# Placement of the Vector engine's wait on its own combine results between expert items

A Trainium2 kernel in raw Bass, reviewed for correctness before it was run.

## The reference

~~~python
import math
import jax, jax.numpy as jnp
from jax import lax
import numpy as np
D_MODEL = 1024
BATCH = 1
SEQ = 256
DEPTH = 2
CHUNK = 64
HEAD_DIM = 64
N_HEADS = D_MODEL // HEAD_DIM
N_SB_HEADS = N_HEADS // 2
N_RET_HEADS = N_HEADS - N_SB_HEADS
D_SB = N_SB_HEADS * HEAD_DIM
D_RET = N_RET_HEADS * HEAD_DIM
D_IN_EVEN = 3 * D_SB + 4 * D_RET
SB_BLOCK = 128
N_C_HEADS = N_HEADS
LEFT_CHUNKS = 8
BAND = (LEFT_CHUNKS + 1) * CHUNK
MAX_REL = 4 * CHUNK
D_FF_DENSE = 256 * (-(-(8 * D_MODEL // 3) // 256))
D_FF_EXPERT = 7 * D_MODEL // 2
N_EXPERTS = 8
TOP_K = 2
ROPE_BASE = 10000.0
LN_EPS = 1e-5
N_EVEN = (DEPTH + 1) // 2
N_ODD = DEPTH // 2
DEEPNORM_ALPHA = (2 * DEPTH) ** 0.25
DEEPNORM_BETA = (8 * DEPTH) ** -0.25
kernel_name = "hybrid_stickbreak_retention_chunkattn_moe"
def layer_norm(x, g, b):
    xf = x.astype(jnp.float32)
    mu = jnp.mean(xf, axis=-1, keepdims=True)
    var = jnp.mean(jnp.square(xf - mu), axis=-1, keepdims=True)
    return ((xf - mu) * lax.rsqrt(var + LN_EPS) * g + b).astype(x.dtype)
def rotary(x, pos):
    half = HEAD_DIM // 2
    inv_freq = ROPE_BASE ** (-jnp.arange(half, dtype=jnp.float32) / half)
    ang = pos.astype(jnp.float32)[:, None] * inv_freq[None, :]
    cos = jnp.cos(ang)[None, :, None, :]
    sin = jnp.sin(ang)[None, :, None, :]
    x1, x2 = x[..., :half], x[..., half:]
    return jnp.concatenate([x1 * cos - x2 * sin, x1 * sin + x2 * cos], axis=-1)
def stick_breaking(q, k, v):
    S = q.shape[2]
    scale = HEAD_DIM ** -0.5
    outs = []
    for blk in range(S // SB_BLOCK):
        t0 = blk * SB_BLOCK
        t1 = t0 + SB_BLOCK
        z = jnp.einsum('bhqd,bhkd->bhqk', q[:, :, t0:t1], k[:, :, :t1]) * scale
        valid = jnp.arange(t1)[None, :] < (t0 + jnp.arange(SB_BLOCK))[:, None]
        log_1m = jnp.where(valid, jax.nn.log_sigmoid(-z), 0.0)
        suffix = lax.cumsum(log_1m, axis=3, reverse=True) - log_1m
        w = jnp.where(valid, jnp.exp(jax.nn.log_sigmoid(z) + suffix), 0.0)
        outs.append(jnp.einsum('bhqk,bhkd->bhqd', w, v[:, :, :t1]))
    return jnp.concatenate(outs, axis=2)
def retention(q, k, v):
    B, S, H, d = q.shape
    n_chunks = S // CHUNK
    gamma = 1.0 - 2.0 ** (-5.0 - jnp.arange(H, dtype=jnp.float32))
    log_g = jnp.log(gamma)
    i = jnp.arange(CHUNK, dtype=jnp.float32)
    diff = i[:, None] - i[None, :]
    decay_in = jnp.where(diff >= 0, jnp.exp(log_g[:, None, None] * jnp.maximum(diff, 0.0)), 0.0)
    decay_q = jnp.exp(log_g[:, None] * (i + 1.0))[..., None]
    decay_k = jnp.exp(log_g[:, None] * (CHUNK - 1.0 - i))[..., None]
    decay_c = jnp.exp(log_g * CHUNK)[:, None, None]
    def to_chunks(t):
        return t.reshape(B, n_chunks, CHUNK, H, d).transpose(1, 0, 3, 2, 4)
    def step(state, inp):
        qc, kc, vc = inp
        inner = jnp.einsum('bhid,bhjd->bhij', qc, kc) * decay_in
        out = (jnp.einsum('bhij,bhjd->bhid', inner, vc)
               + jnp.einsum('bhid,bhde->bhie', qc, state) * decay_q)
        state = state * decay_c + jnp.einsum('bhjd,bhje->bhde', kc * decay_k, vc)
        return state, out
    state0 = jnp.zeros((B, H, d, d), jnp.float32)
    _, o = lax.scan(step, state0, (to_chunks(q), to_chunks(k), to_chunks(v)))
    return o.transpose(1, 0, 3, 2, 4).reshape(B, S, H, d)
def chunk_attention(q, k, v, bias_table):
    B, S, H, d = q.shape
    n_chunks = S // CHUNK
    pad = LEFT_CHUNKS * CHUNK
    scale = HEAD_DIM ** -0.5
    k_pad = jnp.pad(k, ((0, 0), (pad, 0), (0, 0), (0, 0)))
    v_pad = jnp.pad(v, ((0, 0), (pad, 0), (0, 0), (0, 0)))
    rel = jnp.arange(CHUNK)[:, None] + pad - jnp.arange(BAND)[None, :]
    rel_idx = jnp.clip(rel, -MAX_REL, MAX_REL) + MAX_REL
    bias = bias_table[:, rel_idx].astype(jnp.float32)
    def one_chunk(c):
        start = c * CHUNK
        q_c = lax.dynamic_slice_in_dim(q, start, CHUNK, axis=1)
        k_b = lax.dynamic_slice_in_dim(k_pad, start, BAND, axis=1)
        v_b = lax.dynamic_slice_in_dim(v_pad, start, BAND, axis=1)
        s = jnp.einsum('bqhd,bkhd->bhqk', q_c, k_b).astype(jnp.float32) * scale + bias
        key_pos = start - pad + jnp.arange(BAND)
        s = jnp.where((key_pos >= 0)[None, None, None, :], s, -jnp.inf)
        p = jax.nn.softmax(s, axis=-1)
        return jnp.einsum('bhqk,bkhd->bqhd', p.astype(v.dtype), v_b)
    o = lax.map(one_chunk, jnp.arange(n_chunks))
    return o.transpose(1, 0, 2, 3, 4).reshape(B, S, H * d)
def even_mixer(x, w_in, ret_gn_g, w_out):
    B, S, _ = x.shape
    h = x @ w_in
    splits = [D_SB, 2 * D_SB, 3 * D_SB, 3 * D_SB + D_RET, 3 * D_SB + 2 * D_RET, 3 * D_SB + 3 * D_RET]
    q_sb, k_sb, v_sb, q_r, k_r, v_r, g_r = jnp.split(h, splits, axis=-1)
    def sb_heads(t):
        return t.reshape(B, S, N_SB_HEADS, HEAD_DIM).transpose(0, 2, 1, 3).astype(jnp.float32)
    o_sb = stick_breaking(sb_heads(q_sb), sb_heads(k_sb), sb_heads(v_sb))
    o_sb = o_sb.transpose(0, 2, 1, 3).reshape(B, S, D_SB)
    def ret_heads(t):
        return t.reshape(B, S, N_RET_HEADS, HEAD_DIM).astype(jnp.float32)
    pos = jnp.arange(S)
    qr = rotary(ret_heads(q_r), pos) * HEAD_DIM ** -0.5
    kr = rotary(ret_heads(k_r), pos)
    o_r = retention(qr, kr, ret_heads(v_r))
    mu = jnp.mean(o_r, axis=-1, keepdims=True)
    var = jnp.mean(jnp.square(o_r - mu), axis=-1, keepdims=True)
    o_r = ((o_r - mu) * lax.rsqrt(var + LN_EPS)).reshape(B, S, D_RET) * ret_gn_g
    o_r = jax.nn.silu(g_r.astype(jnp.float32)) * o_r
    o = jnp.concatenate([o_sb, o_r], axis=-1).astype(x.dtype)
    return o @ w_out
def odd_mixer(x, w_qkv, rel_bias, w_out):
    B, S, _ = x.shape
    q, k, v = jnp.split(x @ w_qkv, 3, axis=-1)
    shp = (B, S, N_C_HEADS, HEAD_DIM)
    o = chunk_attention(q.reshape(shp), k.reshape(shp), v.reshape(shp), rel_bias)
    return o.astype(x.dtype) @ w_out
def swiglu(x, w_gate, w_up, w_down):
    return (jax.nn.silu(x @ w_gate) * (x @ w_up)) @ w_down
def moe_swiglu(x, w_router, b_router, w_gate, w_up, w_down):
    B, S, D = x.shape
    xt = x.reshape(B * S, D)
    logits = xt.astype(jnp.float32) @ w_router.astype(jnp.float32) + b_router.astype(jnp.float32)
    top_val, top_idx = lax.top_k(logits, TOP_K)
    gates = jax.nn.softmax(top_val, axis=-1)
    combine = jnp.sum(jax.nn.one_hot(top_idx, N_EXPERTS, dtype=jnp.float32) * gates[..., None], axis=1)
    y = jnp.zeros((B * S, D), jnp.float32)
    for e in range(N_EXPERTS):
        h = jax.nn.silu(xt @ w_gate[e]) * (xt @ w_up[e])
        y = y + combine[:, e:e + 1] * (h @ w_down[e]).astype(jnp.float32)
    return y.astype(x.dtype).reshape(B, S, D)
def setup_inputs(seed: int = 0) -> dict:
    key = jax.random.key(seed)
    ks = jax.random.split(key, 24)
    def nrm(k, shape, scale):
        return jax.random.normal(k, shape, jnp.float32) * scale
    d = D_MODEL
    beta = DEEPNORM_BETA
    return {
        'x': nrm(ks[0], (BATCH, SEQ, d), 1.0),
        'even_ln1_g': 1.0 + nrm(ks[1], (N_EVEN, d), 0.02),
        'even_ln1_b': nrm(ks[2], (N_EVEN, d), 0.02),
        'even_w_in': nrm(ks[3], (N_EVEN, d, D_IN_EVEN), d ** -0.5),
        'even_ret_gn_g': 1.0 + nrm(ks[4], (N_EVEN, D_RET), 0.02),
        'even_w_out': nrm(ks[5], (N_EVEN, d, d), d ** -0.5 * beta),
        'even_ln2_g': 1.0 + nrm(ks[6], (N_EVEN, d), 0.02),
        'even_ln2_b': nrm(ks[7], (N_EVEN, d), 0.02),
        'even_w_gate': nrm(ks[8], (N_EVEN, d, D_FF_DENSE), d ** -0.5),
        'even_w_up': nrm(ks[9], (N_EVEN, d, D_FF_DENSE), d ** -0.5),
        'even_w_down': nrm(ks[10], (N_EVEN, D_FF_DENSE, d), D_FF_DENSE ** -0.5 * beta),
        'odd_ln1_g': 1.0 + nrm(ks[11], (N_ODD, d), 0.02),
        'odd_ln1_b': nrm(ks[12], (N_ODD, d), 0.02),
        'odd_w_qkv': nrm(ks[13], (N_ODD, d, 3 * d), d ** -0.5),
        'odd_rel_bias': nrm(ks[14], (N_ODD, N_C_HEADS, 2 * MAX_REL + 1), 0.5),
        'odd_w_out': nrm(ks[15], (N_ODD, d, d), d ** -0.5 * beta),
        'odd_ln2_g': 1.0 + nrm(ks[16], (N_ODD, d), 0.02),
        'odd_ln2_b': nrm(ks[17], (N_ODD, d), 0.02),
        'odd_w_router': nrm(ks[18], (N_ODD, d, N_EXPERTS), d ** -0.5),
        'odd_b_router': nrm(ks[19], (N_ODD, N_EXPERTS), 0.01),
        'odd_w_gate': nrm(ks[20], (N_ODD, N_EXPERTS, d, D_FF_EXPERT), d ** -0.5),
        'odd_w_up': nrm(ks[21], (N_ODD, N_EXPERTS, d, D_FF_EXPERT), d ** -0.5),
        'odd_w_down': nrm(ks[22], (N_ODD, N_EXPERTS, D_FF_EXPERT, d), D_FF_EXPERT ** -0.5 * beta),
    }
def reference(x, even_ln1_g, even_ln1_b, even_w_in, even_ret_gn_g, even_w_out,
              even_ln2_g, even_ln2_b, even_w_gate, even_w_up, even_w_down,
              odd_ln1_g, odd_ln1_b, odd_w_qkv, odd_rel_bias, odd_w_out,
              odd_ln2_g, odd_ln2_b, odd_w_router, odd_b_router,
              odd_w_gate, odd_w_up, odd_w_down):
    alpha = DEEPNORM_ALPHA
    for layer in range(DEPTH):
        i = layer // 2
        if layer % 2 == 0:
            mix = even_mixer(x, even_w_in[i], even_ret_gn_g[i], even_w_out[i])
            x = layer_norm(alpha * x + mix, even_ln1_g[i], even_ln1_b[i])
            ffn = swiglu(x, even_w_gate[i], even_w_up[i], even_w_down[i])
            x = layer_norm(alpha * x + ffn, even_ln2_g[i], even_ln2_b[i])
        else:
            mix = odd_mixer(x, odd_w_qkv[i], odd_rel_bias[i], odd_w_out[i])
            x = layer_norm(alpha * x + mix, odd_ln1_g[i], odd_ln1_b[i])
            ffn = moe_swiglu(x, odd_w_router[i], odd_b_router[i],
                             odd_w_gate[i], odd_w_up[i], odd_w_down[i])
            x = layer_norm(alpha * x + ffn, odd_ln2_g[i], odd_ln2_b[i])
    return x
_drawn_inputs = setup_inputs
def setup_inputs(seed=0):
    import zlib
    import numpy as np
    out = dict(_drawn_inputs(seed))
    spreads = {}
    factors = {'even_ret_gn_g': 20.936, 'odd_ln2_g': 8.153, 'odd_ln2_b': 8.214, 'odd_b_router': 6.632}
    for name, (base, spread) in spreads.items():
        noise = np.random.default_rng([zlib.crc32(name.encode()), seed]).standard_normal(out[name].shape)
        drawn = base * np.exp(spread * noise) if base else spread * noise
        out[name] = __import__('jax').numpy.asarray(drawn.astype(out[name].dtype))
    for name, factor in factors.items():
        out[name] = (out[name] * factor).astype(out[name].dtype)
    return out
~~~

## The kernel before

This version passed the check below.

Parts that the change does not touch are left out, as marked.

~~~python
from contextlib import ExitStack
import concourse.bass as bass
import numpy as np
from concourse import mybir
F32 = mybir.dt.float32
F32R = mybir.dt.float32r
I32 = mybir.dt.int32
ALU = mybir.AluOpType
ACT = mybir.ActivationFunctionType
AX = mybir.AxisListType.X
P = 128
D = 1024
T = 256
TT = T // P
KC = D // P
HD = 64
CHUNK = 64
N_SB = 8
N_RET = 8
N_C = 16
F_DENSE = 2816
F_EXP = 3584
N_EXP = 8
MAX_REL = 256
ALPHA = 4.0 ** 0.25
EPS = 1e-5
UC = 2048
RAW = 6
SPLIT = 3
MASKED = -1e30
IN_BLOCKS = 7
OUT_UNITS = 4
FF_BLOCKS = F_DENSE // 256
DOWN_UNITS = F_DENSE // 256
QKV_BLOCKS = 6
U_IN = 0
U_OUT = U_IN + 2 * IN_BLOCKS
U_FF = U_OUT + OUT_UNITS
U_DOWN = U_FF + 2 * FF_BLOCKS
U_QKV = U_DOWN + DOWN_UNITS
U_OUT2 = U_QKV + 2 * QKV_BLOCKS
U_MOE = U_OUT2 + OUT_UNITS
E_BLOCKS = F_EXP // 512
ITEM_UNITS = 6 * E_BLOCKS
MAX_SECOND = (2 * T) // (P + 1)
# ... lines 46 to 53 left out
def trunk_kernel(nc, x, xT, ln_g, ln_b, w_in, gn_g, w_out, w_gate, w_up, w_down, w_qkv, bias_win,
                 w_out2, w_router, b_router, e_gate, e_up, e_down, tables, consts, out):
    ctx = ExitStack()
    with ctx:
        def sem(name):
            return ctx.enter_context(nc.semaphore(name))
        def sb(stack, name, shape, dt=F32):
            return stack.enter_context(nc.sbuf_tensor(name, shape, dt))
# ... lines 62 to 139 left out
        ps = ctx.enter_context(nc.psum_tensor("ps", [P, 8, 512], F32))
# ... lines 141 to 233 left out
        scattered = sem("scattered")
        combined = sem("combined")
        stored = sem("stored")
        dense = []
# ... lines 238 to 266 left out
        def _(sp):
# ... lines 268 to 289 left out
            sp.wait_ge(routed, 1)
            n_second = sp.value_load(second[0:1, 0:1], min_val=0, max_val=MAX_SECOND)
            with sp.Fori(0, MAX_SECOND) as s:
                with sp.If(n_second > s):
                    e = sp.value_load(second[0:1, bass.ds(s + 1, 1)], min_val=0, max_val=N_EXP - 1)
                    load_item(s + N_EXP, e)
# ... lines 296 to 366 left out
        def _(pe):
# ... lines 368 to 607 left out
            def run_item(item):
# ... lines 609 to 680 left out
                for t in range(TT):
                    for h in range(2):
# ... lines 683 to 687 left out
                        m.then_inc(scattered, 1)
                pe.wait_ge(combined, item * 4 + 4)
            with pe.Fori(0, N_EXP) as item:
                run_item(item)
            pe.wait_ge(routed, 1)
            n_second = pe.value_load(second[0:1, 0:1], min_val=0, max_val=MAX_SECOND)
            with pe.Fori(0, MAX_SECOND) as s:
                with pe.If(n_second > s):
                    run_item(s + N_EXP)
        @block.scalar
        def _(act):
# ... lines 699 to 872 left out
            act.wait_ge(routed, 1)
            n_second = act.value_load(second[0:1, 0:1], min_val=0, max_val=MAX_SECOND)
            with act.Fori(0, MAX_SECOND) as s:
                with act.If(n_second > s):
                    run_item(s + N_EXP, False, False)
            norm(3)
        @block.vector
        def _(dve):
# ... lines 881 to 904 left out
            def heads(v):
                return v.rearrange("p (h d) -> p h d", d=HD)
            def per_head(v):
                return v.unsqueeze(2).broadcast_to((P, N_RET, HD))
            dve.wait_ge(ret_pv, 4)
            for t in range(TT):
                dve.tensor_reduce(gn_s[:, 0, t, :], heads(bank(6 + t)), AX, ALU.add).then_inc(gn_step, 1)
                dve.wait_ge(gn_step, 2 * t + 1)
                dve.scalar_tensor_tensor(out=heads(ret_o[:, t, :]), in0=per_head(gn_s[:, 0, t, :]),
                                         scalar=-1.0 / HD, in1=heads(bank(6 + t)), op0=ALU.mult,
                                         op1=ALU.add).then_inc(gn_step, 1)
            for t in range(TT):
                dve.wait_ge(gn_sq, t + 1)
                dve.tensor_reduce(gn_s[:, 1, t, :], heads(ret_sq[:, t, :]), AX, ALU.add).then_inc(gn_step, 1)
            dve.wait_ge(aux_landed[3], 16)
            n = 4 + TT
            for t in range(TT):
                dve.wait_ge(gn_std, t + 1)
                dve.reciprocal(gn_s[:, 0, t, :], gn_s[:, 2, t, :]).then_inc(gn_step, 1)
                n += 1
                dve.wait_ge(gn_step, n)
                dve.tensor_tensor(heads(ret_o[:, t, :]), heads(ret_o[:, t, :]), per_head(gn_s[:, 0, t, :]),
                                  ALU.mult).then_inc(gn_step, 1)
                n += 1
                dve.wait_ge(gn_step, n)
                dve.tensor_tensor(ret_o[:, t, :], ret_o[:, t, :], gn_row, ALU.mult).then_inc(gn_step, 1)
                n += 1
                dve.wait_ge(gn_step, n)
                dve.tensor_tensor(ret_o[:, t, :], ret_o[:, t, :], tokm[:, t, 4, :], ALU.mult).then_inc(ret_out, 1)
            for j in range(2):
                dve.wait_ge(oT_hi_ready, 4 + j + 1)
                c = slice(4 + 2 * j, 6 + 2 * j)
                rest(oT_lo[:, c, :].rearrange("p a t -> p (a t)"), bank(j),
                     oT_hi[:, c, :].rearrange("p a t -> p (a t)"), oT_lo_ready)
            for k in range(OUT_UNITS):
                rest_unit(U_OUT + k + SPLIT)
            def norm(n, branch):
                if branch:
                    dve.wait_ge(branch_done[n], 1)
                    for t in range(TT):
                        for h in range(2):
                            s = x_tok[:, t, h * 512:(h + 1) * 512]
                            if n == 0 and t == 0 and h == 0:
                                dve.wait_ge(aux_landed[0], 16)
                            dve.scalar_tensor_tensor(out=s, in0=s, scalar=ALPHA, in1=bank(4 + 2 * t + h),
                                                     op0=ALU.mult, op1=ALU.add).then_inc(ln_res, 1)
                    dve.wait_ge(ln_res, 4 * (n + 1))
                k = 4 * n
                for t in range(TT):
                    dve.tensor_reduce(small[:, 1 + t:2 + t], x_tok[:, t, :], AX, ALU.add).then_inc(ln_sum, 1)
                for t in range(TT):
                    dve.wait_ge(ln_sum, TT * n + t + 1)
                    dve.tensor_scalar(small[:, 4 + t:5 + t], small[:, 1 + t:2 + t], -1.0 / D, None,
                                      ALU.mult).then_inc(ln_step, 1)
                for t in range(TT):
                    dve.wait_ge(ln_std, TT * n + t + 1)
                    dve.reciprocal(small[:, 10 + t:11 + t], small[:, 8 + t:9 + t]).then_inc(ln_step, 1)
                dve.wait_ge(aux_landed[2], 32 * (n + 1))
                for t in range(TT):
                    dve.wait_ge(ln_step, k + 2 + t + 1)
                    dve.tensor_scalar(x_tok[:, t, :], x_tok[:, t, :], small[:, 4 + t:5 + t], small[:, 10 + t:11 + t],
                                      ALU.add, ALU.mult).then_inc(ln_sc, 1)
                    dve.wait_ge(ln_sc, 2 * (TT * n + t) + 1)
                    dve.tensor_tensor(x_tok[:, t, :], x_tok[:, t, :], norm_gb[:, 0, :], ALU.mult).then_inc(ln_sc, 1)
                    dve.wait_ge(ln_sc, 2 * (TT * n + t) + 2)
                    dve.tensor_tensor(x_tok[:, t, :], x_tok[:, t, :], norm_gb[:, 1, :], ALU.add).then_inc(ln_done, 1)
            def split_xT(n):
                for j in range(4):
                    dve.wait_ge(xT_hi_ready, 4 * (n + 1) + j + 1)
                    c = slice(2 * j, 2 * j + 2)
                    rest(xT_lo[:, c, :].rearrange("p a t -> p (a t)"), bank(j),
                         xT_hi[:, c, :].rearrange("p a t -> p (a t)"), xT_lo_ready)
            norm(0, True)
            split_xT(0)
            def ff_lo(b):
                dve.wait_ge(hT_hi_ready, b + 1)
                c = slice(2 * b, 2 * b + 2)
                rest(hT_lo[:, c, :].rearrange("p a t -> p (a t)"), ff_h[:, b % 2, :],
                     hT_hi[:, c, :].rearrange("p a t -> p (a t)"), hT_lo_ready)
            for b in range(FF_BLOCKS):
                rest_unit(U_FF + 2 * b + SPLIT)
                if b >= 1:
                    ff_lo(b - 1)
                dve.wait_ge(ff_silu, b + 1)
                dve.wait_ge(ff_done, 2 * b + 2)
                dve.tensor_tensor(ff_h[:, b % 2, :], ff_g[:, b % 2, :], bank(2 * (b % 2) + 1),
                                  ALU.mult).then_inc(ff_prod, 1)
                rest_unit(U_FF + 2 * b + 1 + SPLIT)
            ff_lo(FF_BLOCKS - 1)
            for k in range(DOWN_UNITS):
                rest_unit(U_DOWN + k + SPLIT)
            norm(1, True)
            split_xT(1)
            for u in range(U_QKV, U_OUT2):
                rest_unit(u + SPLIT)
            def c_lo(p):
                dve.wait_ge(c_oT_hi, p + 1)
                rest(oT_lo[:, p, :], bank(4 + p % 2)[:, 0:T], oT_hi[:, p, :], c_oT_lo)
            dve.wait_ge(aux_landed[4], 16)
            for p in range(N_C // 2):
                b0 = 2 * (p % 2)
                dve.wait_ge(c_scored, p + 1)
                if p >= 2:
                    dve.wait_ge(c_exped, 4 * (p - 1))
                bias = c_bias[:, 2 * p:2 * p + 2, :]
                dve.scalar_tensor_tensor(out=c_s[:, p % 2, :, 0:P], in0=ps[:, b0:b0 + 2, 0:P], scalar=HD ** -0.5,
                                         in1=bias[:, :, P:T], op0=ALU.mult, op1=ALU.add).then_inc(c_biased, 1)
                dve.scalar_tensor_tensor(out=c_s[:, p % 2, :, P:P + T], in0=ps[:, b0:b0 + 2, P:P + T],
                                         scalar=HD ** -0.5, in1=bias, op0=ALU.mult, op1=ALU.add).then_inc(c_biased, 1)
                dve.wait_ge(c_masked, 2 * (p + 1))
                dve.tensor_reduce(c_max[:, p, :, 0], c_s[:, p % 2, :, 0:P], AX, ALU.max,
                                  negate=True).then_inc(c_maxed, 1)
                dve.tensor_reduce(c_max[:, p, :, 1], c_s[:, p % 2, :, P:P + T], AX, ALU.max,
                                  negate=True).then_inc(c_maxed, 1)
                if p >= 1:
                    c_lo(p - 2) if p >= 2 else None
                dve.wait_ge(c_exped, 4 * (p + 1))
                dve.reciprocal(c_inv[:, p], c_sum[:, p]).then_inc(c_recip, 1)
                dve.wait_ge(c_recip, p + 1)
                for h in range(2):
                    for t, s in ((0, slice(0, P)), (1, slice(P, P + T))):
                        dve.tensor_scalar(c_p[:, p % 2, h, s], c_p[:, p % 2, h, s], c_inv[:, p, h, t:t + 1], None,
                                          ALU.mult).then_inc(c_normed, 1)
            c_lo(N_C // 2 - 2)
            c_lo(N_C // 2 - 1)
            for k in range(OUT_UNITS):
                rest_unit(U_OUT2 + k + SPLIT)
            norm(2, True)
            for t in range(TT):
                dve.wait_ge(xk_hi_ready, t + 1)
                rest(xk_lo[:, t, :], x_tok[:, t, :], xk_hi[:, t, :], xk_lo_ready)
            dve.wait_ge(wr_split, 1)
            rest(wr_lo[:, :, :], wr[:, :, :], wr_hi[:, :, :], wr_split)
            split_xT(2)
            done = [4]
            def step(i):
                i.then_inc(r_step, 1)
                done[0] += 1
                dve.wait_ge(r_step, done[0])
            dve.wait_ge(x_turned, 12)
            for t in range(TT):
                dve.wait_ge(xk_lo_ready, t + 1)
                dve.tensor_scalar(x_tok[:, t, :], x_tok[:, t, :], ALPHA, None, ALU.mult).then_inc(x_scaled, 1)
            dve.wait_ge(logits_done, 1)
            dve.wait_ge(aux_landed[6], 16)
            dve.wait_ge(r_step, 4)
            step(dve.tensor_tensor(logit[:, :, :], bank(4)[:, 0:TT * N_EXP].rearrange("p (t e) -> p t e", t=TT),
                                   br[:, :].unsqueeze(1).broadcast_to((P, TT, N_EXP)), ALU.add))
            step(dve.tensor_reduce(top[:, 0, :], logit[:, :, :], AX, ALU.max, negate=True))
            step(dve.tensor_copy(top[:, 1, :], top[:, 0, :]))
            for t in range(TT):
                lj = logit[:, t, :].unsqueeze(1).broadcast_to((P, N_EXP, N_EXP))
                le = logit[:, t, :].unsqueeze(2).broadcast_to((P, N_EXP, N_EXP))
                step(dve.tensor_tensor(gt[:, t], lj, le, ALU.is_gt))
                step(dve.tensor_tensor(eq[:, t], lj, le, ALU.is_equal))
                step(dve.tensor_tensor(eq[:, t], eq[:, t], tri8[:, 0], ALU.mult))
                step(dve.tensor_tensor(gt[:, t], gt[:, t], eq[:, t], ALU.add))
                step(dve.tensor_reduce(rank[:, t, :], gt[:, t], AX, ALU.add))
            dve.tensor_scalar(picked[:, :, :], rank[:, :, :], 2.0, None, ALU.is_lt).then_inc(picked_ready, 1)
            dve.wait_ge(picked_ready, 1)
            dve.wait_ge(r_exp, 2)
            step(dve.tensor_tensor(ex[:, :, :], ex[:, :, :], picked[:, :, :], ALU.mult))
            step(dve.tensor_reduce(top[:, 2, :], ex[:, :, :], AX, ALU.add))
            step(dve.reciprocal(top[:, 3, :], top[:, 2, :]))
            for t in range(TT):
                step(dve.tensor_scalar(route[:, :, 1, t], ex[:, t, :], top[:, 3, t:t + 1], None, ALU.mult))
            dve.wait_ge(slots_done, 1)
            c5 = bank(5)
            step(dve.tensor_copy(over[:, 0, :], c5[:, 16:24]))
            step(dve.tensor_tensor(over[:, 1, :], over[:, 0, :], c5[:, 24:32], ALU.add))
            step(dve.scalar_tensor_tensor(out=rank[:, 0, :], in0=c5[:, 0:8], scalar=1.0, in1=picked[:, 0, :],
                                          op0=ALU.add, op1=ALU.mult))
            step(dve.tensor_tensor(rank[:, 1, :], c5[:, 8:16], over[:, 0, :], ALU.subtract))
            step(dve.scalar_tensor_tensor(out=rank[:, 1, :], in0=rank[:, 1, :], scalar=1.0, in1=picked[:, 1, :],
                                          op0=ALU.add, op1=ALU.mult))
            for t in range(TT):
                step(dve.tensor_scalar(route[:, :, 0, t], rank[:, t, :], -1.0, None, ALU.add))
            step(dve.tensor_scalar(over[:, 2, :], over[:, 1, :], -float(P), None, ALU.is_lt))
            step(dve.tensor_tensor(gt[:, 0], over[:, 2, :].unsqueeze(1).broadcast_to((P, N_EXP, N_EXP)),
                                   tri8[:, 1], ALU.mult))
            step(dve.tensor_reduce(over[:, 3, :], gt[:, 0], AX, ALU.add))
            step(dve.tensor_reduce(second_f[:, 0:1], over[:, 2, :], AX, ALU.add))
            for s in range(MAX_SECOND):
                step(dve.scalar_tensor_tensor(out=over[:, 0, :], in0=over[:, 3, :], scalar=float(s + 1),
                                              in1=over[:, 2, :], op0=ALU.is_equal, op1=ALU.mult))
                step(dve.tensor_tensor(over[:, 0, :], over[:, 0, :], num8[:, :], ALU.mult))
                step(dve.tensor_reduce(second_f[:, s + 1:s + 2], over[:, 0, :], AX, ALU.add))
            dve.tensor_copy(second[:, :], second_f[:, :]).then_inc(routed, 1)
            def item_rest(item, j):
                u = U_MOE + j
                dve.wait_ge(hi_ready, item * ITEM_UNITS + (u + 1))
                dve.tensor_tensor(w_lo[:, u % SPLIT, :], raw[:, u % RAW, :], w_hi[:, u % SPLIT, :].bitcast(F32),
                                  ALU.subtract).then_inc(lo_ready, 1)
            def run_item(item, e, slots, carried, carries):
                blocks = item * E_BLOCKS
                def used(j):
                    if j + SPLIT < ITEM_UNITS:
                        item_rest(item, j + SPLIT)
                    elif carries:
                        item_rest(item + 1, j + SPLIT - ITEM_UNITS)
                dve.tensor_copy(cur[:, :, :], route[:, bass.ds(e, 1), :, :].rearrange("p a b t -> p (a b) t")).then_inc(pick_ready, 1)
                dve.wait_ge(pick_ready, item * 3 + 1)
                for t in range(TT):
                    m = dve.tensor_scalar(pick[:, t, :], slots, cur[:, 0, t:t + 1], None, ALU.is_equal)
                m.then_inc(pick_ready, 1)
                for t in range(TT):
                    m = dve.tensor_scalar(pick_r[:, t, :], slots, cur[:, 0, t:t + 1], None, ALU.is_equal)
                m.then_inc(pick_ready, 1)
                for h in range(2):
                    dve.wait_ge(gathered, item * 4 + (2 + h + 1))
                    dve.tensor_copy(g_lo[:, 4 * h:4 * h + 4, :].rearrange("p a t -> p (a t)"),
                                    bank(2 + h)).then_inc(g_lo_ready, 1)
                if not carried:
                    for j in range(SPLIT):
                        item_rest(item, j)
                j = 0
                for b in range(E_BLOCKS + 1):
                    if b < E_BLOCKS:
                        used(j)
                        used(j + 1)
                        j += 2
                    if b >= 1:
                        dve.wait_ge(mT_hi_ready, blocks + b)
                        rest(mT_lo[:, (b - 1) % 2].rearrange("p a t -> p (a t)"), bank(6 + (b - 1) % 2),
                             mT_hi[:, (b - 1) % 2].rearrange("p a t -> p (a t)"), mT_lo_ready)
                    if b < E_BLOCKS:
                        used(j)
                        used(j + 1)
                        j += 2
                        dve.wait_ge(m_silu, blocks + (b + 1))
                        dve.wait_ge(up_done, blocks + (b + 1))
                        dve.tensor_tensor(m_h[:, b % 2, :], m_g[:, b % 2, :], bank(2 * (b % 2) + 1),
                                          ALU.mult).then_inc(m_prod, 1)
                    if b >= 1:
                        used(j)
                        used(j + 1)
                        j += 2
                for h in range(2):
                    dve.wait_ge(y_hi_ready, item * 2 + (h + 1))
                    rest(y_lo[:, h * 512:(h + 1) * 512], bank(4 + h), y_hi[:, h * 512:(h + 1) * 512], y_lo_ready)
                for t in range(TT):
                    for h in range(2):
                        dve.wait_ge(scattered, item * 4 + (2 * t + h + 1))
                        s = x_tok[:, t, h * 512:(h + 1) * 512]
                        dve.scalar_tensor_tensor(out=s, in0=bank(2 * t + h), scalar=cur[:, 1, t:t + 1], in1=s,
                                                 op0=ALU.mult, op1=ALU.add).then_inc(combined, 1)
                dve.wait_ge(combined, item * 4 + 4)
            dve.wait_ge(x_scaled, 2)
            with dve.Fori(0, N_EXP - 1) as item:
                run_item(item, item, slots0, True, True)
            run_item(N_EXP - 1, N_EXP - 1, slots0, True, False)
            dve.wait_ge(routed, 1)
            n_second = dve.value_load(second[0:1, 0:1], min_val=0, max_val=MAX_SECOND)
            with dve.Fori(0, MAX_SECOND) as s:
                with dve.If(n_second > s):
                    e = dve.value_load(second[0:1, bass.ds(s + 1, 1)], min_val=0, max_val=N_EXP - 1)
                    run_item(s + N_EXP, e, slots1, False, False)
            norm(3, False)
def constants():
    r, c = np.arange(P)[:, None], np.arange(P)[None, :]
    full = np.ones((P, P))
    parts = [r == c, -1.0 * (r >= c), -full, r < c, full * c, full * (c + P)]
    return np.stack([np.asarray(a, np.float32) for a in parts], axis=1)
def rotation_tables():
    half = HD // 2
    pos = np.arange(T, dtype=np.float64)
    ang = pos[:, None] * 10000.0 ** (-np.arange(half, dtype=np.float64) / half)[None, :]
    gamma = 1.0 - 2.0 ** (-5.0 - np.arange(N_RET, dtype=np.float64))
    grow = gamma[None, :] ** pos[:, None]
    q, k = (grow * HD ** -0.5)[:, :, None], (1.0 / grow)[:, :, None]
    cos, sin = np.cos(ang)[:, None, :], np.sin(ang)[:, None, :]
    tab = np.stack([q * cos, q * sin, k * cos, k * sin], axis=1).reshape(T, 4, N_RET * half)
    return np.ascontiguousarray(tab.reshape(TT, P, 4, 256).transpose(1, 0, 2, 3).astype(np.float32))
def kernel(**inputs):
    import concourse.bacc as bacc
    from concourse.bass_utils import run_bass_kernel_spmd as run
    a = {k: np.asarray(v) for k, v in inputs.items()}
    x = a["x"].reshape(T, D)
    at = MAX_REL + P + np.arange(P)[:, None] - np.arange(T)[None, :]
    arrays = {
        "x": x, "xT": x.T,
        "ln_g": np.concatenate([a["even_ln1_g"], a["even_ln2_g"], a["odd_ln1_g"], a["odd_ln2_g"]]),
        "ln_b": np.concatenate([a["even_ln1_b"], a["even_ln2_b"], a["odd_ln1_b"], a["odd_ln2_b"]]),
        "w_in": a["even_w_in"][0], "gn_g": a["even_ret_gn_g"], "w_out": a["even_w_out"][0],
        "w_gate": a["even_w_gate"][0], "w_up": a["even_w_up"][0], "w_down": a["even_w_down"][0],
        "w_qkv": a["odd_w_qkv"][0], "bias_win": a["odd_rel_bias"][0][:, at].transpose(1, 0, 2),
        "w_out2": a["odd_w_out"][0], "w_router": a["odd_w_router"][0], "b_router": a["odd_b_router"],
        "e_gate": a["odd_w_gate"][0], "e_up": a["odd_w_up"][0], "e_down": a["odd_w_down"][0],
        "tables": rotation_tables(), "consts": constants(),
    }
    nc = bacc.Bacc("TRN2", target_bir_lowering=False, num_devices=1)
    arrays = {k: np.ascontiguousarray(v) for k, v in arrays.items()}
    args = [nc.dram_tensor(k, v.shape, F32, kind="ExternalInput").ap() for k, v in arrays.items()]
    out = nc.dram_tensor("out", (T, D), F32, kind="ExternalOutput").ap()
    trunk_kernel(nc, *args, out)
    return run(nc, [arrays], core_ids=[0]).results[0]["out"].reshape(1, T, D)
~~~

## The change

The Vector engine adds each expert item's output into `x_tok` with four `scalar_tensor_tensor` instructions that count up `combined`. Instead of waiting for those four at the end of every item, the engine now waits at the head of the next item, just before `cur` is overwritten. The loop's back edge and register work can then overlap the tail of the combine. One wait after both loops, computed from `n_second`, covers the last item before the final layer norm reads `x_tok`.

~~~diff
--- before.py
+++ after.py
@@ -1101,8 +1101,9 @@
                     if j + SPLIT < ITEM_UNITS:
                         item_rest(item, j + SPLIT)
                     elif carries:
                         item_rest(item + 1, j + SPLIT - ITEM_UNITS)
+                dve.wait_ge(combined, item * 4)
                 dve.tensor_copy(cur[:, :, :], route[:, bass.ds(e, 1), :, :].rearrange("p a b t -> p (a b) t")).then_inc(pick_ready, 1)
                 dve.wait_ge(pick_ready, item * 3 + 1)
                 for t in range(TT):
                     m = dve.tensor_scalar(pick[:, t, :], slots, cur[:, 0, t:t + 1], None, ALU.is_equal)
@@ -1147,9 +1148,8 @@
                         dve.wait_ge(scattered, item * 4 + (2 * t + h + 1))
                         s = x_tok[:, t, h * 512:(h + 1) * 512]
                         dve.scalar_tensor_tensor(out=s, in0=bank(2 * t + h), scalar=cur[:, 1, t:t + 1], in1=s,
                                                  op0=ALU.mult, op1=ALU.add).then_inc(combined, 1)
-                dve.wait_ge(combined, item * 4 + 4)
             dve.wait_ge(x_scaled, 2)
             with dve.Fori(0, N_EXP - 1) as item:
                 run_item(item, item, slots0, True, True)
             run_item(N_EXP - 1, N_EXP - 1, slots0, True, False)
@@ -1158,8 +1158,9 @@
             with dve.Fori(0, MAX_SECOND) as s:
                 with dve.If(n_second > s):
                     e = dve.value_load(second[0:1, bass.ds(s + 1, 1)], min_val=0, max_val=N_EXP - 1)
                     run_item(s + N_EXP, e, slots1, False, False)
+            dve.wait_ge(combined, n_second * 4 + N_EXP * 4)
             norm(3, False)
 def constants():
     r, c = np.arange(P)[:, None], np.arange(P)[None, :]
     full = np.ones((P, P))
~~~

## The check

The check is the build for the chip, then a run in the instruction-level simulator with its race detector on. The run must end, and the outputs must be finite and agree with the reference within bounds. The ways it can end:

A. it passes
B. a data race: two accesses to the same memory (SBUF, PSUM or DRAM) that nothing orders, a PSUM bank conflict among them
C. a semaphore race: a wait that different increments can meet, or an increment or clear that is not ordered with a wait and can change what the wait sees
D. deadlock or hang: instructions wait on each other for ever, whether the build finds the cycle, the simulator stops, or the run times out
E. NaN or inf turns up in an output or on the way
F. wrong values: finite, but they differ from the reference by more than the check allows
G. a read of memory that was never written or still holds another tile's data, or an access out of bounds
H. the build refuses the kernel: no space, an operand or instruction that the hardware rules do not allow, or a check of the builder such as low-precision accumulation
I. the chip stops the program with an error

## The review, before the run

**What the old wait ordered.** `combined` is raised only by the Vector engine, four times per item. The end-of-item wait protected three things:
- `cur`, read as the scalar `cur[:, 1, t:t + 1]` and rewritten by the next item's `tensor_copy(cur...)`;
- `x_tok`, read and written by every item's combine;
- the first read of `x_tok` in `norm(3, False)`.

The Trainium skill, "VectorE: DVE Perf Modes", says the pipeline drain does not make a same-engine read-after-write safe, so each of these still needs a semaphore.

**Counts over the first loop.** Item i leaves `combined` at 4(i+1), and the new wait at the head of item i asks for `item * 4`.
- Item 0 asks for 0 and passes at once. No earlier combine exists, and the scaling of `x_tok` is covered by `dve.wait_ge(x_scaled, 2)`.
- Items 1 to 6 ask for 4 to 24.
- The peeled item `N_EXP - 1` asks for 28, which the seven loop items have produced.

**Counts over the second loop.** `MAX_SECOND` is 512 // 129 = 3. The branch `n_second > s` is taken for s = 0 up to n_second − 1 with no gaps. Item s+8 asks for 32 + 4s: 32, 36, 40. Each equals the full count of the preceding items. A trip not taken neither waits nor increments.

**After the loops.** `n_second * 4 + N_EXP * 4` gives 32, 36, 40 or 44, exactly the total raised. With n_second = 0 it still waits for item 7. Nothing overshoots, so there is no hang on this count.

**Accesses between the old and new wait positions.** In the first loop only the back edge lies between. After item 7 there are `wait_ge(routed, 1)` and the load of `second`. In the second loop there is also the load of `e`. These read `second`, written long before under `routed`, and touch neither `cur` nor `x_tok`. No vector instruction slipped across.

**cur.** The new wait stands before `dve.tensor_copy(cur...)`, so the last combine's scalar read is complete first. The following `wait_ge(pick_ready, item * 3 + 1)` is unchanged.

**x_tok.** The next item's combine follows its head wait. `norm(3, False)` has no branch wait, so the post-loop wait is its only guard, and it is present. The Scalar engine's part of `norm(3)` is not shown. Its only input change would come through `ln_sum` and `ln_step`, which are still raised after that wait.

**PSUM banks 0–3.** The combine reads `bank(2 * t + h)`. The Tensor engine keeps its own `pe.wait_ge(combined, item * 4 + 4)` before reusing them, and that line is untouched.

**Semaphore ordering.** Increments of `combined` for item i+1 require `scattered` of item i+1. The Tensor engine raises that only after passing its wait on item i. Only one engine increments, and the waits ask for the exact settled count, so no other increment can satisfy them. `pick_ready` is still raised after the previous combine is known complete, so engines that depend on it gain no earlier start.

**Build.** `item * 4` has the form of waits already in use. `n_second` already has to live through the second loop, because `n_second > s` is tested on each trip. Using it once more afterwards extends its life slightly. `e` from the same kind of load already serves in `bass.ds(e, 1)`, so arithmetic on a loaded value should be accepted.

**Shapes, dtypes and numerics.** Nothing changes in operands, order of additions or uninitialised state.

**Least trusted place.** `dve.wait_ge(combined, n_second * 4 + N_EXP * 4)` is the only wait in the shown code built from a loaded value rather than a loop index. A wrong count there would hang or expose `x_tok`, but the arithmetic closes for all four values of `n_second`.

A 94%, B 2%, C 1%, D 1%, E 0%, F 0%, G 0%, H 2%, I 0%.

Forecast: A.

## The result

The version passed the check.

## An earlier try

An earlier version of this change failed with a data race:

~~~text
RaceCondition: Single-core race (core 0)
READ(x_tok) without proper synchronization with prior op WRITE(x_tok) which is DVE instruction #855, but this READ is only synchronized with DVE instructions through #854.
Prior Instruction I-8028 : DVE TensorScalarPtr wait:S[scattered]>=29 out=[dt.float32@x_tok_set:[[2048, 128], [1, 512]]] in=[dt.float32@ps_set:[[4096, 128], [1, 512]], dt.float32@cur_set+2:[[4, 128], [1, 1]], dt.float32@x_tok_set:[[2048, 128], [1, 512]]] op0=AluOpType.mult reverse0=False op1=AluOpType.add reverse1=False apply_transpose=False is_tensor_scalar_addr=False is_scalar_tensor_tensor=True is_tensor_tensor_scan=False negate_second_output=False  update:S[combined]++1
Current Instruction I-8343 : DVE TensorReduce out=[dt.float32@small_set+1:[[64, 128], [1, 1]]] in=[dt.float32@x_tok_set:[[2048, 128], [1, 1024]]] op=AluOpType.add axis=AxisListType.X  update:S[ln_sum]++1
~~~

From that version to this one:

~~~diff
--- before.py
+++ after.py
@@ -1153,18 +1153,19 @@
             with dve.Fori(0, N_EXP - 1) as item:
                 run_item(item, item, slots0, True, True)
             run_item(N_EXP - 1, N_EXP - 1, slots0, True, False)
             dve.wait_ge(routed, 1)
             n_second = dve.value_load(second[0:1, 0:1], min_val=0, max_val=MAX_SECOND)
             with dve.Fori(0, MAX_SECOND) as s:
                 with dve.If(n_second > s):
                     e = dve.value_load(second[0:1, bass.ds(s + 1, 1)], min_val=0, max_val=N_EXP - 1)
                     run_item(s + N_EXP, e, slots1, False, False)
+            dve.wait_ge(combined, n_second * 4 + N_EXP * 4)
             norm(3, False)
 def constants():
     r, c = np.arange(P)[:, None], np.arange(P)[None, :]
     full = np.ones((P, P))
     parts = [r == c, -1.0 * (r >= c), -full, r < c, full * c, full * (c + P)]
     return np.stack([np.asarray(a, np.float32) for a in parts], axis=1)
 def rotation_tables():
     half = HD // 2
     pos = np.arange(T, dtype=np.float64)
~~~

## Which parts matter

Each of these was run through the same check:

- the change without its part at lines 1105 to 1105 (from `dve.tensor_copy(cur[:, :, :], route[:, bass.ds(e, 1), :, :].rearrange(`) of the kernel before: failed with a data race ("RaceCondition: Single-core race (core 0) / WRITE(cur) without proper synchronization with prior op READ(cur) which is DVE instruction #376, but this WRITE is only synchronized with DVE instructions through #374. / Prior Instruction I-7891 : DVE TensorScalarPtr wait:S[scattered]>=R[DVE_tmp_7888] out=[dt.float32@x_tok_set+512:[[2048, 128], [1, 512]]] in=[dt.float32@ps_set+512:[[4096, 128], [1, 512]], dt.float32@cur_set+2:[[4, 128], [1, 1]], dt.float32@x_tok_set+512:[[2048, 128], [1, 512]]] op0=AluOpType.mult reverse0=False op1=AluOpType.add reverse1=False ")
- the change without its part at lines 1151 to 1151 (from `dve.wait_ge(combined, item * 4 + 4)`) of the kernel before: passed the check
- the change without its part at lines 1162 to 1162 (from `norm(3, False)`) of the kernel before: failed with a data race ("RaceCondition: Single-core race (core 0) / READ(x_tok) without proper synchronization with prior op WRITE(x_tok) which is DVE instruction #855, but this READ is only synchronized with DVE instructions through #854. / Prior Instruction I-8028 : DVE TensorScalarPtr wait:S[scattered]>=29 out=[dt.float32@x_tok_set:[[2048, 128], [1, 512]]] in=[dt.float32@ps_set:[[4096, 128], [1, 512]], dt.float32@cur_set+2:[[4, 128], [1, 1]], dt.float32@x_tok_set:[[2048, 128], [1, 512]]] op0=AluOpType.mult reverse0=False op1=AluOpType.add reverse1=False apply_transpose=False ")

## Why

The old `dve.wait_ge(combined, item * 4 + 4)` stood at the end of every item. Of the hazards that it covered in the Vector engine's own queue, two have no other guard, and each of the two new waits takes over one of them. The runs with a part left out show that both new waits are needed.

**`cur` between items.** Each combine reads `scalar=cur[:, 1, t:t + 1]`, and the next item begins by overwriting `cur` with `dve.tensor_copy(cur[:, :, :], ...)`. Both are Vector instructions, and without a wait nothing orders the write after the read.

The new `dve.wait_ge(combined, item * 4)` stands directly before that copy. Items 0 to i−1 raise `combined` to exactly 4i, so item i asks for the full count of its predecessors. Item 0 asks for 0 and passes at once; item 7 asks for 28.

With that line left out, the check reported `WRITE(cur) without proper synchronization with prior op READ(cur)`. The prior instruction has `x_tok_set+512` and `cur_set+2`, which is the combine for t = 0, h = 1. Its wait is on a register, so the wait itself does not tell the trip.

**`x_tok` before the last norm.** `norm(3, False)` skips the branch wait on `ln_res` and starts with `tensor_reduce` over `x_tok[:, t, :]`. A wait at the head of items cannot cover the last item, because no item follows it.

The earlier try lacked the wait after the loops and failed there. Its prior instruction waits for `S[scattered]>=29`, and 7 · 4 + 1 = 29, so it is the first combine of the peeled item 7. The reader is the first reduce, which writes `small_set+1` and raises `ln_sum`. The present version adds `dve.wait_ge(combined, n_second * 4 + N_EXP * 4)`, the total of all increments, and passes.

**`x_tok` between items.** Here there is a second chain. The Tensor engine passes `pe.wait_ge(combined, item * 4 + 4)` before the next item, and the next combine waits for that item's `scattered`. The head wait gives the same order directly. No run separates the two.

**PSUM banks read by the combine.** The Tensor engine's own wait on `combined` is unchanged, so banks 0 to 3 are guarded as before.

**The deleted wait.** Keeping the old wait together with both new ones also passed. Correctness therefore does not depend on the deletion.

**Small slips.** A head wait of `item * 4 + 4` would ask for increments that the same item makes later in the same queue, so the Vector engine would stop (not run). A wait after the loops for `N_EXP * 4` alone would leave the last second-pass item uncovered whenever `n_second` is above 0 (not run).

**What is not settled.** In the earlier try the uncovered write belongs to item 7. Had a second-pass item run, its head wait for 32 would have ordered item 7's four combines. This suggests that `n_second` was 0 on the check's input, though no run prints it. If so, the counts 36, 40 and 44 rest on arithmetic alone. Whether the move saves any time is not shown either.

## On a chip

The two hazards are between instructions of one engine. For the read of `x_tok` in the last norm, the Trainium skill's page "VectorE: DVE Perf Modes" reports that the drain does not make a same-engine read-after-write safe on trn2, so an order by semaphore is due on silicon as well. In that page's measurement one Vector instruction in between removed the stale read, and each reduce here has at least one between it and the combines that wrote its data, so nothing shows that this code would go wrong on a chip without the wait. For the write after a read on `cur` the page reports nothing; there the evidence is the race detector's. The pass leaves open the second-pass counts if `n_second` was 0 in the run, which rests on the code and the earlier report. It also leaves open any gain in time, about which nothing is shown.

## The review in hindsight

The forecast was right. The deciding step was to list what the old wait protected (`cur`, `x_tok` between items, the first read in `norm(3, False)`) and to find a replacement for each. The review called the wait after the loops the "only guard" for `norm(3, False)`, and the earlier try's failure bears that out. The run without the head wait bears out the point on `cur`.

One step is loose. The review justifies all three from the rule on same-engine read-after-write, yet `cur` is a write after a read, which that rule does not state. The report on `cur` shows that the detector demands order there too. The review's paragraph on `x_tok` names the head wait alone for the order between items; the chain through the Tensor engine's wait and `scattered`, which the review gives under semaphore ordering, provides that order too.

## What to carry to other kernels

When a wait moves from the end of a loop body to its head, list every access that the old wait ordered, and give the last trip its own wait before whatever reads the result after the loop. Here each of the two replacements, left out alone, produced a data race between instructions of the same engine. Check that the head wait asks for the full count of earlier trips and nothing from its own. Where the final count depends on a runtime number, work it out for each value, because one run may exercise only one of them.
